# A change to a kernel

A Trainium2 kernel in raw Bass. Each change is traced through the code before it is run; then its result is given, and at the end why.

## The inputs

From the reference program:

~~~python
D_MODEL = 1024
BATCH = 1
SEQ = 256
DEPTH = 2
GRID_W = 64
CTX_LEN = 256
HEAD_DIM = 64
MIX_WIDTH = D_MODEL
RET_WIDTH = MIX_WIDTH // 4
SSD_WIDTH = MIX_WIDTH // 2
NA_WIDTH = MIX_WIDTH - RET_WIDTH - SSD_WIDTH
RET_HEADS = RET_WIDTH // HEAD_DIM
RET_DK = HEAD_DIM
SSD_HEADS = SSD_WIDTH // HEAD_DIM
SSD_HEADDIM = HEAD_DIM
SSD_GROUPS = 2
SSD_STATE = 64
SSD_CONV = 3
NA_HEADS = NA_WIDTH // HEAD_DIM
NA_WIN_ROWS = 8
NA_WIN_COLS = 16
NA_QBLOCK_COLS = 16
NA_KEY_COLS = NA_QBLOCK_COLS + NA_WIN_COLS
SCAN_CHUNK = 128
N_EXPERTS = 16
N_GROUPS = 4
EXPERTS_PER_GROUP = N_EXPERTS // N_GROUPS
TOP_K = 2
D_EXPERT = D_MODEL // 2
ROPE_BASE = 10000.0
EPS = 1e-6
IN_COLS = 4 * RET_WIDTH + 2 * SSD_WIDTH + 2 * SSD_GROUPS * SSD_STATE + 2 * SSD_HEADS + 3 * NA_WIDTH
SSD_XBC = SSD_WIDTH + 2 * SSD_GROUPS * SSD_STATE
SSD_XB = SSD_WIDTH + SSD_GROUPS * SSD_STATE
kernel_name = "hybrid_prefix_retention_ssd_natten_moe"
~~~

The reference program's inputs, by name, type and shape:

~~~text
x: float32 [1, 256, 1024]
c: float32 [1, 1024]
ctx: float32 [1, 256, 1024]
c_ctx: float32 [1024]
w_mod: float32 [2, 1024, 6144]
b_mod: float32 [2, 6144]
norm_mix: float32 [2, 1024]
norm_ffn: float32 [2, 1024]
w_in: float32 [2, 1024, 3088]
w_out: float32 [2, 1024, 1024]
ret_decay_f: float32 [2, 4]
ret_decay_b: float32 [2, 4]
ssd_conv_w: float32 [2, 3, 768]
ssd_conv_b: float32 [2, 768]
ssd_dt_bias_f: float32 [2, 8]
ssd_dt_bias_b: float32 [2, 8]
ssd_a_log_f: float32 [2, 8]
ssd_a_log_b: float32 [2, 8]
ssd_d: float32 [2, 8]
ssd_norm: float32 [2, 512]
na_q_norm: float32 [2, 64]
na_k_norm: float32 [2, 64]
na_rpb: float32 [2, 4, 15, 31]
router_w: float32 [1024, 16]
router_b: float32 [16]
w_gate: float32 [2, 16, 1024, 512]
w_up: float32 [2, 16, 1024, 512]
w_down: float32 [2, 16, 512, 1024]
~~~

## The kernel

This version passes the check below. Parts that the changes do not touch are left out, as marked.

~~~python
from contextlib import ExitStack
import math
import numpy as np
import concourse.bass as bass
from concourse import mybir
F32 = mybir.dt.float32
U32 = mybir.dt.uint32
I32 = mybir.dt.int32
ALU = mybir.AluOpType
ACT = mybir.ActivationFunctionType
AX = mybir.AxisListType
P = 128
D = 1024
KD = D // P
DEPTH = 2
GRID = 64
CTX = 256
SEQ = 256
TOK = CTX + SEQ
NT = TOK // P
# ... lines 21 to 24 left out
NE = 16
# ... lines 26 to 31 left out
CAP = P
# ... lines 33 to 36 left out
C_ID, C_LE, C_GT, C_GE, C_LT, C_ONE, C_DRET, C_FLIP = (P * i for i in range(8))
# ... lines 38 to 40 left out
C_TRI = C_SIN + 128
C_IOTA = C_TRI + 16
C_TOK = C_IOTA + P
C_EXP = C_TOK + 4
N_CONST = C_EXP + NE
# ... lines 46 to 80 left out
def trunk(nc, ins, out):
    x, ctx_in = ins["x"], ins["ctx"]
    es = ExitStack()
    with es:
        sems = {}
        def S(name):
            if name not in sems:
                sems[name] = es.enter_context(nc.semaphore(name))
            return sems[name]
        def per_layer(name, l):
            T = len(tiles(l))
            jobs = in_jobs(l)
# ... lines 93 to 99 stand in the diff
                "vw_dve": 6, "st_pe": 6, "h_dve": 6, "mix_tr": KD, "mixT": KD,
                "diag0": len(segs(l)), "row0": len(segs(l)), "diag1": len(segs(l)), "row1": len(segs(l)),
# ... lines 102 to 115 stand in the diff
        def sb(name, *shape):
            return es.enter_context(nc.sbuf_tensor(name, [P, *shape], F32))
        h = sb("h", NT, D)
        featT = sb("featT", KD, TOK)
        tokA = sb("tokA", NT, D)
        ring = sb("ring", 2, SLOT)
        const = sb("const", N_CONST)
        colp = sb("colp", DEPTH, N_COLP)
        condT = sb("condT", KD, 2)
        silT = sb("silT", KD, 2)
        mod = sb("mod", DEPTH, 48, 2)
        modA = sb("modA", DEPTH, 2, KD, 2)
# ... lines 128 to 138 left out
        def carve(*shape):
            n = int(np.prod(shape))
            at = cursor[0]
            cursor[0] += n
            assert cursor[0] <= ARENA
            v = arena[:, at:at + n]
            if len(shape) == 2:
                v = v.rearrange("p (a b) -> p a b", a=shape[0])
            elif len(shape) == 3:
                v = v.rearrange("p (a b c) -> p a b c", a=shape[0], b=shape[1])
            elif len(shape) == 4:
                v = v.rearrange("p (a b c d) -> p a b c d", a=shape[0], b=shape[1], c=shape[2])
            return v
# ... lines 152 to 188 left out
        grow = carve(2, D)
# ... lines 190 to 202 left out
        EX = carve(288)
# ... lines 204 to 210 left out
        cursor[0] = 0
        slots = [ring[:, 0, :], ring[:, 1, :]] + [carve(SLOT) for _ in range(4)]
# ... lines 213 to 219 stand in the diff
        XT = carve(2, KD, P)
        Yb = carve(2, D)
# ... lines 222 to 227 left out
        chosen = carve(NT * 4, 4)
# ... lines 229 to 231 left out
        tmp16 = carve(NT, NE)
        pos2 = carve(2, NT)
        first2 = carve(2, NT)
        gate2 = carve(2, NT)
# ... lines 236 to 242 stand in the diff
        affT = hs[0:NE, :]
        ps = es.enter_context(nc.psum_tensor("ps", [P, 8, 512], F32))
        ident = const[:, C_ID:C_ID + P]
        LE, GT, GE, LT, ONE = (const[:, c:c + P] for c in (C_LE, C_GT, C_GE, C_LT, C_ONE))
# ... lines 247 to 258 left out
        def heads(ap, n):
            return ap.rearrange("p (a b) -> p a b", a=n)
# ... lines 261 to 271 left out
        def spread(ap, n):
            return ap.unsqueeze(2).to_broadcast([P, ap.shape[1], n])
        def repeat(ap, n):
            return ap.unsqueeze(1).to_broadcast([P, n, ap.shape[1]])
        def tiles(l):
            return list(range(NT)) if l < DEPTH - 1 else [2, 3]
# ... lines 278 to 299 left out
        def segs(l):
            return [0, 1] if l < DEPTH - 1 else [1]
# ... lines 302 to 358 left out
        def sum_order(l):
            T = len(tiles(l))
            return [(n, t) for n in (1, 0) for t in range(T)]
        def backs(l, q, n_round):
            T = len(tiles(l))
            return (n_round * (2 * T // 4) + (q // 4 + 1)) * 16
        def X(name, l):
            return S(f"{name}_{l}")
        def job(r, i, c=0):
            return r * NE + (i * 2 + c)
# ... lines 369 to 378 left out
        def _(sp):
            sp.dma_start(const[:, :], ins["consts"]).then_inc(S("ld_const"), 16)
            sp.dma_start(condT[:, :, :], ins["condT"]).then_inc(S("ld_cond"), 16)
            sp.dma_start(h[:, 0:2, :], ctx_in.rearrange("(t p) d -> p t d", p=P)).then_inc(S("ld_h0"), 16)
            sp.dma_start(h[:, 2:4, :], x.rearrange("(t p) d -> p t d", p=P)).then_inc(S("ld_h1"), 16)
            sp.dma_start(rw[:, :, :], ins["router_w"].rearrange("(k p) e -> p k e", p=P)).then_inc(S("ld_rw"), 16)
            rbt = ins["router_b"]
            sp.dma_start(rb[:, :], bass.AP(rbt.tensor, 0, [[0, P], [1, NE]])).then_inc(S("ld_rb"), 16)
            for l in range(DEPTH):
                sp.dma_start(colp[:, l, :], ins["colp"][l]).then_inc(S("ld_colp"), 16)
            def load_static(piece):
# ... lines 390 to 399 left out
                sp.dma_start(dst, src.rearrange("(k p) c -> p k c", p=P)).then_inc(S(f"piece{k}"), 16)
            def small(l):
                rp = ins["rowp"]
                sp.dma_start(rowp, bass.AP(rp.tensor, l * N_ROWP, [[0, P], [1, N_ROWP]])).then_inc(S("ld_rowp"), 16)
                rpb = ins["na_rpb"]
                for half, dr0 in ((0, 5), (1, 4)):
                    for hd in range(NA_H):
                        base = ((l * NA_H + hd) * 15 + dr0) * 31 + 15 - (GRID - 1)
                        sp.dma_start(bias[64 * half:64 * half + 64, hd, :, :],
                                     bass.AP(rpb.tensor, base, [[1, 64], [31, 6], [1, 64]])
                                     ).then_inc(S("ld_bias"), 16)
            for l in range(DEPTH):
                nt = len(tiles(l))
                mine = [q for q in static_pieces() if l == (max(q[1] - 1, 0) if q[0] == "mod" else q[1])]
                if l > 0:
# ... lines 415 to 421 stand in the diff
                        sp.wait_ge(S(name), upto(name, ll, value))
                    load_static(piece)
                    if l == 0 and m == 4:
                        small(l)
                def load_expert(e, c, j):
# ... lines 427 to 430 left out
                    w = src[l, e] if isinstance(e, int) else src[l, bass.ds(e, 1)].rearrange("o r c -> (o r) c")
                    sp.dma_start(dst, w.rearrange("(k p) c -> p k c", p=P)).then_inc(S(f"slot{slot}"), 16)
                for n in range(N_OUT):
                    name, ll, value = use_of(("out", l, n))
                    sp.wait_ge(S(name), upto(name, ll, value))
                load_expert(0, 0, 0)
                load_expert(0, 0, 1)
                sp.wait_ge(S("na_out"), upto("na_out", l, nt))
                load_expert(0, 0, 2)
                sp.wait_ge(S("zero_pool"), 1)
                sp.dma_start(rows_out[l][NO_ROW:NO_ROW + 1, :].rearrange("o (p c) -> (o p) c", p=P), zero8[:, :]
                             ).then_inc(X("no_row", l), 16)
                first, R = load_rounds(sp, l)
                for c in range(2):
                    sp.wait_ge(S(f"gathered{c}"), first * (NE // 2 * 16) + 16)
                for j in range(3):
                    load_expert(1, 1, j)
                with sp.Fori(first * (NE // 2) + 1, (first + R) * (NE // 2)) as i:
                    for c in range(2):
                        sp.wait_ge(S("up_pe"), job(0, i, c - 1))
                        load_expert((i % (NE // 2)) * 2 + c, c, 0)
# ... lines 452 to 458 stand in the diff
            sp.wait_ge(S("stored"), 16)
        @block.tensor
        def _(pe):
            mm = nc.tensor.matmul
# ... lines 463 to 472 left out
            def mod_unit(l, u):
                n, c = divmod(u * mod_width(l), 512)
                if c == 0:
                    pe.wait_ge(S(f"piece{slot_of(('mod', l, n))}"), landed(("mod", l, n)))
# ... lines 477 to 494 left out
            def norm_transpose(l, which, ts):
                pe.wait_ge(S(which + "_hn"), upto(which + "_hn", l, len(ts)))
                if which == "a":
                    pe.wait_ge(S("mod_evac"), upto("mod_evac", l, 1))
                else:
# ... lines 500 to 512 stand in the diff
                    W = piece(("in", l, p), w)
# ... lines 514 to 521 left out
                    if kind == "f":
                        c = P * (i % 4)
                        lo = 0 if (l < DEPTH - 1 or i != 5) else CTX
# ... lines 525 to 571 left out
            def decay_sums(l):
# ... lines 573 to 577 left out
                mm(ps[:, 4, 192:288], ONE, Aall[:, :, :], start=True, stop=True).then_inc(S("cum_pe"), 1)
# ... lines 579 to 655 left out
            def scan(l):
# ... lines 657 to 660 left out
                mm(ps[:, 6, :], LT, rbk[:, 0:4, :], start=False, stop=True).then_inc(S("seg_pe"), 1)
# ... lines 662 to 664 left out
            def attention(l):
# ... lines 666 to 690 left out
                def values(n):
# ... lines 692 to 695 left out
                    if n % NA_H == 0 and tile >= 2:
                        pe.wait_ge(S("na_out"), upto("na_out", l, tile - 1))
# ... lines 698 to 714 left out
            def output(l):
                ts = tiles(l)
                pe.wait_ge(S("na_out"), upto("na_out", l, len(ts)))
# ... lines 718 to 728 left out
                for half in range(N_OUT):
                    p = ("out", l, half)
                    pe.wait_ge(S(f"piece{slot_of(p)}"), landed(p))
                    for t in ts:
                        if n >= 2:
                            pe.wait_ge(S("res_dve"), upto("res_dve", l, n - 1))
                        for k in range(KD):
                            i = mm(ps[:, 4 + n % 2, :], featT[:, k, P * t:P * t + P], piece(p)[:, k, :],
# ... lines 737 to 739 left out
            def gate_rows(l, which):
                pe.wait_ge(S(f"diag{which}"), upto(f"diag{which}", l, len(segs(l))))
                if which == 1:
                    pe.wait_ge(S("row0"), upto("row0", l, len(segs(l))))
                for seg in segs(l):
                    for hf in range(2):
                        i = mm(ps[:, 2 * seg + hf, :], ONE, diag[:, seg, 512 * hf:512 * hf + 512],
                               start=True, stop=True)
# ... lines 748 to 754 stand in the diff
                    i = mm(ps[0:NE, 0, P * ts[0]:TOK], rw[:, k, :], featT[:, k, P * ts[0]:TOK],
                           start=k == 0, stop=k == KD - 1)
                i.then_inc(S("rt_pe"), 1)
            def turn_affinities(l):
                pe.wait_ge(S("rt_act"), upto("rt_act", l, 1))
                for t in tiles(l):
                    i = tr(ps[:, 1, NE * t:NE * t + NE], affT[:, P * t:P * t + P], ident[0:NE, 0:NE])
                i.then_inc(S("rt_tr"), 1)
            def turn_back(l):
                for k in range(KD):
                    if k == 4:
                        turn_affinities(l)
                    if k >= 4:
                        pe.wait_ge(S("turn_act"), upto("turn_act", l, k - 3))
                    for t in tiles(l):
# ... lines 770 to 784 stand in the diff
                first, R = load_rounds(pe, l)
                def who(r, i, c):
# ... lines 787 to 795 stand in the diff
                    if not (isinstance(i, int) and 2 * i + c == 0):
                        pe.wait_ge(S("xT_act"), job(r, i, c))
# ... lines 798 to 800 left out
                def wide(r, i, c, m):
                    pe.wait_ge(S("xT_act"), job(r, i, c) + 1)
                    if not (isinstance(i, int) and 2 * i + c == 0):
                        pe.wait_ge(S(("hs_act", "hp_dve")[m]), job(r, i, c))
# ... lines 805 to 809 left out
                def turn_h(r, i, c):
                    pe.wait_ge(S("hp_dve"), job(r, i, c) + 1)
                    if not (isinstance(i, int) and 2 * i + c == 0):
                        pe.wait_ge(S("hT_act"), job(r, i, c))
# ... lines 814 to 816 left out
                def down(r, i, c):
                    pe.wait_ge(S("hT_act"), job(r, i, c) + 1)
                    pe.wait_ge(S(f"slot{3 * (c % 2) + 2}"), (r * (NE // 2) + (i + 1 - (c < 0))) * 16)
                    if not (isinstance(i, int) and 2 * i + c == 0):
                        pe.wait_ge(S("y_dve"), job(r, i, c))
# ... lines 822 to 827 left out
                def pair(r, i, first, last):
                    for c in range(2):
# ... lines 830 to 835 left out
                        if not last:
                            who(r, i, c + 2)
                        if not (first and c == 0):
                            down(r, i, c - 1)
                pe.wait_ge(S("row1"), upto("row1", l, len(segs(l))))
                with pe.Fori(0, R) as n_round:
                    r = n_round + first
                    pe.wait_ge(S("round_dve"), r + 1)
                    who(r, 0, 0)
                    who(r, 0, 1)
# ... lines 846 to 853 left out
            for l in range(DEPTH):
# ... lines 855 to 867 left out
        def _(act):
            A = nc.scalar.activation
            chain = [0]
            def link(ins):
                chain[0] += 1
                ins.then_inc(S("act_chain"), 1)
                act.wait_ge(S("act_chain"), chain[0])
            act.wait_ge(S("ld_cond"), 16)
            A(silT[:, :, :], condT[:, :, :], ACT.Silu).then_inc(S("sil"), 1)
            def mod_rows(l, units):
                for u in units:
                    act.wait_ge(S("mod_pe"), upto("mod_pe", l, u + 1))
# ... lines 880 to 892 stand in the diff
                    i.then_inc(S(which + "_evac"), 1)
            def project(l):
# ... lines 895 to 897 left out
                for n, (name, kind, i, eng) in enumerate(jobs):
# ... lines 899 to 902 left out
                    if kind == "f":
                        if l < DEPTH - 1 or i != 5:
                            A(xpad[:, i, :, 1:CTX + 1], heads(bank, 2), ACT.Identity).then_inc(S("in_act"), 1)
                        else:
                            A(xpad[:, i, 1, 1:CTX + 1], bank[:, CTX:TOK], ACT.Identity).then_inc(S("in_act"), 1)
# ... lines 908 to 913 left out
                    else:
                        A(tokA[:, i, 256:768], bank, ACT.Silu).then_inc(S("in_act"), 1)
# ... lines 916 to 946 left out
            def softplus(l):
                act.wait_ge(S("ld_rowp"), upto("ld_rowp", l, 16))
                A(nA[:, :, :], heads(rowp[:, R_DEC:R_DEC + 24], 2), ACT.Exp).then_inc(S("nA_act"), 1)
# ... lines 950 to 952 left out
            def scan(l):
# ... lines 954 to 957 left out
                A(Eret[:, :, :], heads(ps[:, 6, :], 4), ACT.Exp).then_inc(S("e_act"), 1)
                for n in range(len(STATE_STEPS)):
                    mod_rows(l + 1, mod_at(l + 1, "state", n))
                def decays(n):
# ... lines 962 to 965 left out
                    A(E[:, :, :], heads(flat(6, 1024), SSD_H), ACT.Exp).then_inc(S("e_act"), 1)
# ... lines 967 to 970 left out
                for n in range(len(ts)):
# ... lines 972 to 975 left out
                    A(heads(sq, 2), ssd(line(y2), HD), ACT.Square,
                      accum_out=stat[:, 8 + n:9 + n]).then_inc(S("yss_act"), 1)
# ... lines 978 to 989 left out
            def mixT(l):
                ts = tiles(l)
                lo, hi = P * ts[0], P * ts[-1] + P
                for k in range(KD):
                    act.wait_ge(S("mix_tr"), upto("mix_tr", l, k + 1))
                    A(featT[:, k, lo:hi], ps[:, 6 + k % 2, lo:hi], ACT.Identity).then_inc(S("mixT"), 1)
            def gate_rows(l, which):
                act.wait_ge(S(f"row{which}_pe"), upto(f"row{which}_pe", l, 1))
                for seg in segs(l):
                    A(grow[:, seg, :], flat(2 * seg, 1024), ACT.Identity).then_inc(S(f"row{which}"), 1)
            def affinities(l):
                ts = tiles(l)
                act.wait_ge(S("rt_pe"), upto("rt_pe", l, 1))
                A(affT[:, P * ts[0]:TOK], ps[0:NE, 0, P * ts[0]:TOK], ACT.Sigmoid).then_inc(S("rt_act"), 1)
            def turn_back(l):
                ts = tiles(l)
                act.wait_ge(S("f_tr"), upto("f_tr", l, KD))
                for k in range(KD):
                    act.wait_ge(S("turn_pe"), upto("turn_pe", l, k + 1))
                    A(tokA[:, ts[0]:NT, P * k:P * k + P], heads(ps[:, 4 + k % 4, :], NT)[:, ts[0]:NT, :],
                      ACT.Identity).then_inc(S("turn_act"), 1)
                act.wait_ge(S("turn_act"), upto("turn_act", l, KD))
                act.dma_start(rows_in[l].rearrange("(t p) d -> p t d", p=P), tokA[:, ts[0]:NT, :]
                              ).then_inc(S("f_stored"), 16)
            def experts(l):
                first, R = load_rounds(act, l)
                def turned_x(r, i, c):
                    act.wait_ge(S("xT_pe"), job(r, i, c) + 1)
                    if not (isinstance(i, int) and 2 * i + c < 2):
                        act.wait_ge(S("up_pe"), job(r, i, c) - 1)
                    A(XT[:, c % 2, :, :], heads(flat(5, 1024), KD), ACT.Identity).then_inc(S("xT_act"), 1)
                def silu(r, i, c):
                    act.wait_ge(S("gate_pe"), job(r, i, c) + 1)
                    if not (isinstance(i, int) and 2 * i + c == 0):
                        act.wait_ge(S("hp_dve"), job(r, i, c))
                    A(hs, ps[:, 0, :], ACT.Silu).then_inc(S("hs_act"), 1)
                def turned_h(r, i, c):
                    act.wait_ge(S("hT_pe"), job(r, i, c) + 1)
                    if not (isinstance(i, int) and 2 * i + c == 0):
                        act.wait_ge(S("dn_pe"), job(r, i, c))
                    A(hT[:, :, :], heads(ps[:, 2, :], 4), ACT.Identity).then_inc(S("hT_act"), 1)
                def store(r, i, c):
                    act.wait_ge(S("y_dve"), job(r, i, c) + 1)
# ... lines 1033 to 1045 left out
                with act.Fori(0, R) as n_round:
                    r = n_round + first
# ... lines 1048 to 1054 left out
                    store(r, NE // 2 - 1, 1)
            for l in range(DEPTH):
# ... lines 1057 to 1064 stand in the diff
                norm_evac(l, "a", range(NT))
                project(l)
# ... lines 1067 to 1081 left out
        def _(dve):
            V = nc.vector
            chain = [0]
            def link(ins):
                chain[0] += 1
                ins.then_inc(S("dve_chain"), 1)
                dve.wait_ge(S("dve_chain"), chain[0])
# ... lines 1089 to 1091 left out
            def modulation(l):
                dve.wait_ge(S("ld_colp"), 16 * DEPTH)
# ... lines 1094 to 1096 left out
                for m, c in ((0, L_NMIX), (1, L_NFFN)):
                    i = V.scalar_tensor_tensor(modA[:, l, m, :, :], mod[:, l, 24 * m + 8:24 * m + 16, :], 1.0,
                                               spread(colp[:, l, c:c + 8], 2), ALU.add, ALU.mult)
                i.then_inc(S("modA"), 1)
            def norm_rows(l, which, ts):
                n = len(ts)
                a = slice(ts[0], ts[0] + n)
                dve.wait_ge(S(which + "_sq"), upto(which + "_sq", l, n))
                V.tensor_scalar(stat2[:, a], stat[:, a], 1.0 / D, EPS, ALU.mult, ALU.add
                                ).then_inc(S(which + "_ms"), 1)
                dve.wait_ge(S(which + "_rs"), upto(which + "_rs", l, 1))
# ... lines 1108 to 1113 stand in the diff
                    if eng != "D":
                        continue
                    dve.wait_ge(S("in_pe"), upto("in_pe", l, n + 1))
                    bank = ps[:, n % 4, :]
                    if kind == "dt":
                        dve.wait_ge(S("ld_rowp"), upto("ld_rowp", l, 16))
                        V.tensor_tensor(dtr.rearrange("p (t d) h -> p t (d h)", t=NT), heads(bank[:, 0:64], NT),
                                        repeat(rowp[:, R_DTB:R_DTB + 16], NT), ALU.add).then_inc(S("in_dve"), 1)
# ... lines 1122 to 1165 left out
            def log_decays(l):
# ... lines 1167 to 1175 left out
                V.tensor_tensor(Aall.rearrange("p (t d) h -> p t (d h)", t=NT),
                                DTX.rearrange("p (t d) h -> p t (d h)", t=NT),
                                repeat(nA.rearrange("p d h -> p (d h)"), NT), ALU.mult).then_inc(S("loga"), 1)
# ... lines 1179 to 1188 left out
            def chunk_weights(l):
# ... lines 1190 to 1193 left out
                T = heads(EX[:, 192:288], 2 * NT)
# ... lines 1195 to 1245 left out
            def scan_tail(l, n):
# ... lines 1247 to 1270 left out
                dve.wait_ge(S("yss_act"), upto("yss_act", l, n + 1))
                V.tensor_scalar(stat2[:, 20:21], stat[:, 8 + n:9 + n], 1.0 / (SSD_H * HD), EPS, ALU.mult, ALU.add
                                ).then_inc(S("gn_ms"), 1)
                dve.wait_ge(S("gn_rs"), upto("gn_rs", l, n + 1))
# ... lines 1275 to 1288 left out
            def attention(l):
# ... lines 1290 to 1306 left out
                def normalise(tile):
# ... lines 1308 to 1313 left out
                    o.then_inc(S("na_out"), 1)
# ... lines 1315 to 1323 left out
            def gate_diag(l, which):
                for seg in segs(l):
                    c = 24 * which + 16
                    V.tensor_tensor(heads(diag[:, seg, :], KD), repeat(ident, KD),
                                    spread(mod[:, l, c:c + 8, seg], P), ALU.mult).then_inc(S(f"diag{which}"), 1)
            def residual(l):
                dve.wait_ge(S("row0"), upto("row0", l, len(segs(l))))
# ... lines 1331 to 1340 left out
            def route(l):
                ts = tiles(l)
                T = len(ts)
                t0 = ts[0]
                dve.wait_ge(S("ld_rb"), 16)
                dve.wait_ge(S("rt_tr"), upto("rt_tr", l, 1))
# ... lines 1347 to 1375 left out
                rank(s4, 4 * T, cn)
                link(V.tensor_scalar(cn, cn, 1.5, None, ALU.is_lt))
                after(V.tensor_tensor(cn, cn, spread(d, 4), ALU.mult), "chosen_dve", l, 1)
                ga = gates[:, t0:NT, :]
                link(V.tensor_tensor(ga, af, cn.rearrange("p (t g) e -> p t (g e)", t=T), ALU.mult))
                link(V.tensor_reduce(rsum[:, t0:NT], ga, AX.X, ALU.add))
                link(V.reciprocal(rsum[:, t0:NT], rsum[:, t0:NT]))
                link(V.tensor_tensor(ga, ga, spread(rsum[:, t0:NT], NE), ALU.mult))
            def assign(l):
                ts = tiles(l)
                T, t0 = len(ts), ts[0]
# ... lines 1387 to 1399 stand in the diff
                dve.wait_ge(S("rounds_dve"), upto("rounds_dve", l, 1))
            def experts(l):
                ts = tiles(l)
                T, t0 = len(ts), ts[0]
                first, R = load_rounds(dve, l)
                def slots_of(r, i, c):
                    e = i * 2 + c
# ... lines 1407 to 1414 stand in the diff
                        dve.wait_ge(S(f"gathered{c % 2}"), (r * (NE // 2) + (i + c // 2)) * 16)
                    V.tensor_copy(slot_i[:, c % 2:c % 2 + 1], ps[:, 7, 0:1]).then_inc(S("who_dve"), 1)
                def product(r, i, c):
                    dve.wait_ge(S("hs_act"), job(r, i, c) + 1)
                    dve.wait_ge(S("up_pe"), job(r, i, c) + 1)
                    if not (isinstance(i, int) and 2 * i + c == 0):
                        dve.wait_ge(S("hT_pe"), job(r, i, c))
                    V.tensor_tensor(hp, hs, ps[:, 1, :], ALU.mult).then_inc(S("hp_dve"), 1)
                def result(r, i, c):
                    dve.wait_ge(S("dn_pe"), job(r, i, c) + 1)
                    if not (isinstance(i, int) and 2 * i + c < 2):
# ... lines 1426 to 1436 left out
                def rows_of_round(r):
# ... lines 1438 to 1444 left out
                    pl, pk, tm = place[:, t0:NT, :], pick[:, t0:NT, :], tmp16[:, t0:NT, :]
# ... lines 1446 to 1449 left out
                    for n in range(2):
# ... lines 1451 to 1454 left out
                        step(V.tensor_tensor(tm, pk, pl, ALU.mult))
                        step(V.tensor_reduce(pos2[:, n, t0:NT], tm, AX.X, ALU.add))
                        step(V.tensor_tensor(tm, pk, gates[:, t0:NT, :], ALU.mult))
                        step(V.tensor_reduce(gate2[:, n, t0:NT], tm, AX.X, ALU.add))
                    p, f, w, m = (v[:, :, t0:NT] for v in (pos2, first2, row2, inround))
                    step(V.tensor_scalar(w, p, float(CAP), None, ALU.is_lt))
                    step(V.tensor_scalar(m, p, 0.0, None, ALU.is_ge))
                    step(V.tensor_tensor(m, m, w, ALU.mult))
                    step(V.scalar_tensor_tensor(w, p, -float(NO_ROW), f, ALU.add, ALU.add))
                    step(V.tensor_tensor(w, w, m, ALU.mult))
                    step(V.tensor_scalar(w, w, float(NO_ROW), None, ALU.add))
# ... lines 1466 to 1485 stand in the diff
                    V.tensor_scalar(pl, pl, -float(CAP), None, ALU.add).then_inc(S("round_dve"), 1)
                    dve.wait_ge(S("round_dve"), r + 1)
# ... lines 1488 to 1492 left out
                    pair(r, 0, True, False)
                    with dve.Fori(1, NE // 2 - 1) as i:
# ... lines 1495 to 1508 stand in the diff
                gate_diag(l, 0)
                if l + 1 < DEPTH:
# ... lines 1511 to 1516 stand in the diff
        @block.gpsimd
        def _(pool):
            G = nc.gpsimd
            chain = [0]
            def link(ins):
                chain[0] += 1
                ins.then_inc(S("pool_chain"), 1)
                pool.wait_ge(S("pool_chain"), chain[0])
            def rsqrt(v, n):
                return G.tensor_tensor(v, v, pw[:, 0:n], ALU.pow)
            def rope(l):
                for n, t in enumerate((2, 3)):
# ... lines 1529 to 1540 left out
                    G.tensor_tensor(v, a, b, ALU.add).then_inc(S("rope"), 1)
# ... lines 1542 to 1569 left out
            def scan_tail(l, n):
# ... lines 1571 to 1573 left out
                G.tensor_tensor(dx.rearrange("p (g h) c -> p g h c", g=2),
                                ssd(XV[:, t, :], HD).rearrange("p g (h c) -> p g h c", h=4),
                                spread2(heads(rowp[:, R_D:R_D + SSD_H], 2), HD), ALU.mult).then_inc(S("dx_pool"), 1)
                pool.wait_ge(S("gn_ms"), upto("gn_ms", l, n + 1))
                rsqrt(stat2[:, 16:21], 5).then_inc(S("gn_rs"), 1)
            def experts(l):
                ts = tiles(l)
                T, t0 = len(ts), ts[0]
# ... lines 1582 to 1584 left out
                def gather(r, i, c):
                    pool.wait_ge(S("who_dve"), job(r, i, c) + 1)
                    if not isinstance(i, int):
                        pool.wait_ge(S("xT_pe"), job(r, i, c) - 1)
                    step_on()
# ... lines 1590 to 1595 stand in the diff
                    pool.wait_ge(S("round_dve"), r + 1)
                    for c in range(2):
# ... lines 1598 to 1602 left out
                    pool.wait_ge(S("up_pe"), job(r, NE // 2))
                    for c in range(2):
                        pool.wait_ge(S(f"stored{c}"), (r + 1) * (NE // 2) * 16)
                    step_on()
# ... lines 1607 to 1624 stand in the diff
                pool.wait_ge(S("a_ms"), upto("a_ms", l, 1))
                rsqrt(stat2[:, 0:NT], NT).then_inc(S("a_rs"), 1)
                rope(l)
                pool.wait_ge(S("na_ms"), upto("na_ms", l, 1))
                G.tensor_tensor(rs[:, :, 4:8], rs[:, :, 4:8], pw[:, 0:16].rearrange("p (a b) -> p a b", a=NT), ALU.pow)
                G.tensor_tensor(rs[:, ts[0]:NT, 0:4], rs[:, ts[0]:NT, 0:4],
# ... lines 1631 to 1644 left out
def _layout(i):
# ... lines 1646 to 1648 left out
    col = lambda v: v.reshape(v.shape[0], -1, P).transpose(0, 2, 1)
# ... lines 1650 to 1676 left out
~~~

## The check

Each version is built for the chip and then run in the instruction-level simulator with its race detector on. The run must end, and the outputs must be finite and agree with the reference within bounds. A version can fail by a data race, a semaphore race, a deadlock, NaN or inf, wrong values, a read of memory that it has not written, or a refusal by the build. The simulator fills memory that was never written with NaN and refuses most reads of bytes that still belong to an earlier tile.

## Change 1, to the kernel above

~~~diff
--- before.py
+++ after.py
@@ -93,7 +93,7 @@
             a, d = emptied(jobs, len(jobs))
             table = {
                 "mod_pe": mod_units(l), "mod_row": mod_units(l), "in_pe": len(jobs), "in_act": a, "in_dve": d, "out_pe": N_OUT * T, "res_dve": N_OUT * T,
-                "a_sq": NT, "a_hn": NT, "a_tr": KD, "a_evac": KD, "f_sq": T, "f_hn": T, "f_tr": KD, "f_evac": KD,
+                "a_sq": NT, "a_hn": NT, "a_tr": KD, "a_evac": KD // 2, "a_evac_dve": KD // 2, "f_sq": T, "f_hn": T, "f_tr": KD, "f_evac": KD // 2, "f_evac_dve": KD // 2,
                 "conv_dve": 6, "conv_act": 6, "x_tr": 5, "x_evac": 5, "ret_tr": NT, "ret_evac": NT, "rope": 2,
                 "na_sq": NT, "na_ss": NT, "na_norm": NT, "naT_tr": NT, "naT_evac": NT,
                 "rf_dve": T + 1, "rb_pool": T + 1, "seg_pe": T + 1, "e_act": T + 1,
@@ -102,14 +102,14 @@
                 "ld_rowp": 16, "ld_bias": 16 * 2 * NA_H,
             }
             table.update(dict.fromkeys(("sc_pe", "sl_dve", "mret_dve", "v_pool", "y_pe", "comb_dve", "dx_pool", "yz_dve",
-                                        "yss_act", "gn_ms", "gn_rs", "na_out"), T))
+                                        "yss_act", "gn_ms", "gn_rs", "na_out", "ffn_dve", "h_end"), T))
             table.update(dict.fromkeys(("mf_dve", "mb_pool", "diag_pe"), 2 * T))
             table.update(dict.fromkeys(("s_pe", "mx_dve", "p_act", "pt_pe", "pt_dve", "pv_pe"), NA_H * T))
             table.update({"turn_pe": KD, "turn_act": KD, "f_stored": 16, "chosen_dve": 1, "pos_pe": 1, "rounds_dve": 1,
                           "route_dve": 1})
             table.update(dict.fromkeys(("mod_turned", "mod_evac", "modA", "a_ms", "a_rs", "f_ms", "f_rs", "pad_zero", "na_ms", "na_rs",
                                         "dt_abs", "dt_ln", "nA_act", "loga", "cum_pe", "ex_act", "bias_dve", "row0_pe",
-                                        "row1_pe", "rt_pe", "rt_act", "rt_tr", "h_end"), 1))
+                                        "row1_pe", "rt_pe", "rt_act", "rt_tr", "acc_zero"), 1))
             return table[name]
         def upto(name, l, n):
             return n + sum(per_layer(name, m) for m in range(l))
@@ -213,7 +213,8 @@
         hs = carve(FE)
         hp = carve(FE)
         hT = carve(4, P)
-        onehot = carve(2, NT, P)
+        onehot = carve(NT, P)
+        owner = carve(2, P)
         Xg = carve(1, D)
         assert cursor[0] <= at_gate
         cursor[0] = at_gate + 4 * D
@@ -236,7 +237,6 @@
         row2 = carve(2, NT)
         inround = carve(2, NT)
         row_i = carve(2, NT).bitcast(U32)
-        count = carve(NE)
         few = carve(4)
         gathered = [Xg[:, 0, :], diag[:, 0, :]]
         back = [gathered[0], diag[:, 1, :], Yb[:, 0, :], XT[:, 0, :, :].rearrange("p k c -> p (k c)")]
@@ -415,7 +415,7 @@
                     sp.wait_ge(S("up_pe"), (first + R) * NE)
                 for m, piece in enumerate(mine):
                     if l > 0 and m == 2:
-                        sp.wait_ge(S("h_end"), upto("h_end", l - 1, 1))
+                        sp.wait_ge(S("h_end"), upto("h_end", l - 1, len(tiles(l - 1))))
                         small(l)
                     if before(piece) is not None and not (l > 0 and m < 2):
                         name, ll, value = use_of(before(piece))
@@ -452,7 +452,7 @@
                         load_expert((i % (NE // 2)) * 2 + c, c, 1)
                         sp.wait_ge(S("dn_pe"), job(0, i, c - 1))
                         load_expert((i % (NE // 2)) * 2 + c, c, 2)
-            sp.wait_ge(S("h_end"), upto("h_end", DEPTH - 1, 1))
+            sp.wait_ge(S("h_end"), upto("h_end", DEPTH - 1, 2))
             for l in range(DEPTH):
                 sp.wait_ge(X("no_row", l), 16)
             sp.dma_start(out.rearrange("(t p) d -> p t d", p=P), h[:, 2:4, :]).then_inc(S("stored"), 16)
@@ -500,13 +500,15 @@
                     pe.wait_ge(S("row1"), upto("row1", l, len(segs(l))))
                 for k in range(KD):
                     if k >= 4:
-                        pe.wait_ge(S(which + "_evac"), upto(which + "_evac", l, k - 3))
+                        name = which + ("_evac" if k % 2 == 0 else "_evac_dve")
+                        pe.wait_ge(S(name), upto(name, l, (k - 4) // 2 + 1))
                     for j, t in enumerate(ts):
                         i = tr(ps[:, 1 + k % 4, P * t:P * t + P], tokA[:, t, P * k:P * k + P], ident)
                     i.then_inc(S(which + "_tr"), 1)
             def project(l):
                 jobs = in_jobs(l)
-                pe.wait_ge(S("a_evac"), upto("a_evac", l, KD))
+                pe.wait_ge(S("a_evac"), upto("a_evac", l, KD // 2))
+                pe.wait_ge(S("a_evac_dve"), upto("a_evac_dve", l, KD // 2))
                 for n, (name, kind, i, _) in enumerate(jobs):
                     p = [q[0] for q in IN_PIECES].index(name)
                     w = IN_PIECES[p][2]
@@ -748,7 +750,8 @@
                 i.then_inc(S(f"row{which}_pe"), 1)
             def router(l):
                 ts = tiles(l)
-                pe.wait_ge(S("f_evac"), upto("f_evac", l, KD))
+                pe.wait_ge(S("f_evac"), upto("f_evac", l, KD // 2))
+                pe.wait_ge(S("f_evac_dve"), upto("f_evac_dve", l, KD // 2))
                 pe.wait_ge(S("ld_rw"), 16)
                 pe.wait_ge(S("row1"), upto("row1", l, len(segs(l))))
                 for k in range(KD):
@@ -770,15 +773,10 @@
                         i = tr(ps[:, 4 + k % 4, P * t:P * t + P], featT[:, k, P * t:P * t + P], ident)
                     i.then_inc(S("turn_pe"), 1)
             def places(l):
-                ts = tiles(l)
                 pe.wait_ge(S("chosen_dve"), upto("chosen_dve", l, 1))
-                of = lambda t: chosen[:, 4 * (t - ts[0]):4 * (t - ts[0]) + 4, :]
-                for t in ts:
-                    for u in range(ts[0], t + 1):
-                        mm(ps[:, 3, NE * t:NE * t + NE], ONE if u < t else LT, of(u), start=u == ts[0], stop=u == t)
-                for t in ts:
-                    i = mm(ps[:, 2, 0:NE], ONE, of(t), start=t == ts[0], stop=t == ts[-1])
-                i.then_inc(S("pos_pe"), 1)
+                n = NE * len(tiles(l))
+                mm(ps[:, 3, 0:n], LT, chosen[:, 0:4 * len(tiles(l)), :], start=True, stop=True)
+                mm(ps[:, 2, 0:n], ONE, chosen[:, 0:4 * len(tiles(l)), :], start=True, stop=True).then_inc(S("pos_pe"), 1)
             def experts(l):
                 ts = tiles(l)
                 T = len(ts)
@@ -787,9 +785,7 @@
                     pe.wait_ge(S("onehot_dve"), job(r, i, c) + 1)
                     if not (isinstance(i, int) and 2 * i + c == 0):
                         pe.wait_ge(S("who_dve"), job(r, i, c))
-                    for n in range(T):
-                        o = mm(ps[:, 7, 0:1], onehot[:, c % 2, n, :], const[:, C_TOK + n:C_TOK + n + 1],
-                               start=n == 0, stop=n == T - 1)
+                    o = mm(ps[:, 7, 0:1], owner[:, c % 2, :], ONE[:, 0:1], start=True, stop=True)
                     o.then_inc(S("who_pe"), 1)
                 def turn_x(r, i, c):
                     pe.wait_ge(S(f"gathered{c % 2}"), (r * (NE // 2) + (i + c // 2) + 1) * 16)
@@ -880,13 +876,15 @@
                     A(mod_copy(l, u), mod_row(l, u), ACT.Identity).then_inc(S("mod_row"), 1)
             def square_rows(l, which, ts):
                 for t in ts:
+                    if which == "a" and l > 0:
+                        act.wait_ge(S("h_end"), upto("h_end", l - 1, t + 1))
                     A(tokA[:, t, :], h[:, t, :], ACT.Square, accum_out=stat[:, t:t + 1]).then_inc(S(which + "_sq"), 1)
             def norm_evac(l, which, ts):
                 m = 0 if which == "a" else 1
                 act.wait_ge(S("modA"), upto("modA", l, 1))
-                for k in range(0, KD):
+                for k in range(0, KD, 2):
                     act.wait_ge(S(which + "_tr"), upto(which + "_tr", l, k + 1))
-                    for n, seg in enumerate((segs(l) if which == 'f' else [0, 1])):
+                    for seg in (segs(l) if which == 'f' else [0, 1]):
                         c = slice(CTX * seg, CTX * seg + CTX)
                         i = A(featT[:, k, c], ps[:, 1 + k % 4, c], ACT.Identity,
                               scale=modA[:, l, m, k, seg:seg + 1], bias=mod[:, l, 24 * m + k, seg:seg + 1])
@@ -1057,8 +1055,6 @@
                 if l == 0:
                     act.wait_ge(S("ld_h0"), 16)
                     act.wait_ge(S("ld_h1"), 16)
-                else:
-                    act.wait_ge(S("h_end"), upto("h_end", l - 1, 1))
                 square_rows(l, "a", range(NT))
                 if l == 0:
                     mod_rows(0, range(mod_units(0)))
@@ -1108,6 +1104,16 @@
                 for t in ts:
                     V.tensor_scalar(tokA[:, t, :], h[:, t, :], stat2[:, t:t + 1], None, ALU.mult
                                     ).then_inc(S(which + "_hn"), 1)
+            def norm_evac(l, which):
+                m = 0 if which == "a" else 1
+                dve.wait_ge(S("modA"), upto("modA", l, 1))
+                for k in range(1, KD, 2):
+                    dve.wait_ge(S(which + "_tr"), upto(which + "_tr", l, k + 1))
+                    for seg in (segs(l) if which == "f" else [0, 1]):
+                        c = slice(CTX * seg, CTX * seg + CTX)
+                        i = V.tensor_scalar(featT[:, k, c], ps[:, 1 + k % 4, c], modA[:, l, m, k, seg:seg + 1],
+                                            mod[:, l, 24 * m + k, seg:seg + 1], ALU.mult, ALU.add)
+                    i.then_inc(S(which + "_evac_dve"), 1)
             def project(l):
                 jobs = in_jobs(l)
                 for n, (name, kind, i, eng) in enumerate(jobs):
@@ -1387,13 +1393,18 @@
                 ch = chosen[:, 0:4 * T, :].rearrange("p (t g) e -> p t (g e)", t=T)
                 pl, pk, tm = place[:, t0:NT, :], pick[:, t0:NT, :], tmp16[:, t0:NT, :]
                 dve.wait_ge(S("pos_pe"), upto("pos_pe", l, 1))
-                link(V.tensor_copy(count, ps[:, 2, 0:NE]))
+                sums = tmp16[:, 0:T, :]
+                link(V.tensor_copy(sums, heads(ps[:, 2, 0:NE * T], T)))
+                for n in range(1, T):
+                    link(V.tensor_tensor(sums[:, n, :], sums[:, n, :], sums[:, n - 1, :], ALU.add))
+                count = sums[:, T - 1, :]
                 link(V.tensor_reduce(few[:, 0:1], count, AX.X, ALU.max))
                 link(V.tensor_scalar(few[:, 1:2], few[:, 0:1], float(CAP), 1.0, ALU.is_gt, ALU.add))
                 for n in range(2, T):
                     link(V.tensor_scalar(few[:, 2:3], few[:, 0:1], float(n * CAP), None, ALU.is_gt))
                     link(V.tensor_tensor(few[:, 1:2], few[:, 1:2], few[:, 2:3], ALU.add))
-                link(V.tensor_scalar(pl, heads(ps[:, 3, NE * t0:NE * NT], T), float(CAP + 4096), None, ALU.add))
+                link(V.tensor_scalar(pl, heads(ps[:, 3, 0:NE * T], T), float(CAP + 4096), None, ALU.add))
+                link(V.tensor_tensor(pl[:, 1:T, :], pl[:, 1:T, :], sums[:, 0:T - 1, :], ALU.add))
                 link(V.tensor_tensor(pl, pl, ch, ALU.mult))
                 link(V.tensor_scalar(pl, pl, -4096.0, None, ALU.add))
                 V.tensor_copy(rounds[:, l:l + 1], few[:, 1:2]).then_inc(S("rounds_dve"), 1)
@@ -1407,8 +1418,17 @@
                     if not (isinstance(i, int) and e < 2):
                         dve.wait_ge(S("who_pe"), job(r, i, c) - 1)
                     col = place[:, t0:NT, e:e + 1] if isinstance(e, int) else place[:, t0:NT, bass.ds(e, 1)]
-                    V.tensor_tensor(onehot[:, c % 2, 0:T, :], repeat(const[:, C_IOTA:C_IOTA + P], T),
-                                    col.to_broadcast([P, T, P]), ALU.is_equal).then_inc(S("onehot_dve"), 1)
+                    hot = onehot[:, 0:T, :]
+                    if not (isinstance(i, int) and e < 1):
+                        dve.wait_ge(S("onehot_dve"), job(r, i, c))
+                    V.tensor_tensor(hot, repeat(const[:, C_IOTA:C_IOTA + P], T),
+                                    col.to_broadcast([P, T, P]), ALU.is_equal).then_inc(S("hot_steps"), 1)
+                    dve.wait_ge(S("hot_steps"), job(r, i, c) * 2 + 1)
+                    V.tensor_tensor(hot, hot, spread(const[:, C_TOK:C_TOK + T], P), ALU.mult
+                                    ).then_inc(S("hot_steps"), 1)
+                    dve.wait_ge(S("hot_steps"), job(r, i, c) * 2 + 2)
+                    V.tensor_reduce(owner[:, c % 2, :], hot.rearrange("p t s -> p s t"), AX.X, ALU.add
+                                    ).then_inc(S("onehot_dve"), 1)
                 def who(r, i, c):
                     dve.wait_ge(S("who_pe"), job(r, i, c) + 1)
                     if not (isinstance(i, int) and 2 * i + c < 2):
@@ -1466,20 +1486,14 @@
                     assert counted[0] == STEPS
                     V.tensor_copy(row_i[:, :, t0:NT], w).then_inc(S("row_dve"), 1)
                 def add_rows(n_round, lo, hi):
-                    done = n_round * (4 * T)
                     for q in range(lo, hi):
                         n, t = sum_order(l)[q]
                         dve.wait_ge(X(f"back{q % 4}", l), backs(l, q, n_round))
-                        if q > 0:
-                            dve.wait_ge(X("acc_dve", l), done + 2 * q)
+                        if q >= T:
+                            dve.wait_ge(X("acc_dve", l), n_round * (2 * T) + (q - T + 1))
                         V.scalar_tensor_tensor(tokA[:, t0 + t, :], back[q % 4], gate2[:, n, t0 + t:t0 + t + 1],
-                                               grow[:, (t0 + t) // 2, :], ALU.mult, ALU.mult
-                                               ).then_inc(X("acc_dve", l), 1)
-                        dve.wait_ge(X("acc_dve", l), done + 2 * q + 1)
-                        V.tensor_tensor(h[:, t0 + t, :], h[:, t0 + t, :], tokA[:, t0 + t, :], ALU.add
-                                        ).then_inc(X("acc_dve", l), 1)
+                                               tokA[:, t0 + t, :], ALU.mult, ALU.add).then_inc(X("acc_dve", l), 1)
                 dve.wait_ge(S("row1"), upto("row1", l, len(segs(l))))
-                dve.wait_ge(S("f_stored"), upto("f_stored", l, 16))
                 with dve.Fori(0, R) as n_round:
                     r = n_round + first
                     pl = place[:, t0:NT, :]
@@ -1495,14 +1509,18 @@
                         pair(r, i, False, False)
                     pair(r, NE // 2 - 1, False, True)
                     result(r, NE // 2 - 1, 1)
+                    dve.wait_ge(S("acc_zero"), upto("acc_zero", l, 1))
                     add_rows(n_round, 0, 2 * T)
-                    dve.wait_ge(X("acc_dve", l), n_round * (4 * T) + 4 * T)
-                V.tensor_copy(few[:, 3:4], few[:, 0:1]).then_inc(S("h_end"), 1)
+                    dve.wait_ge(X("acc_dve", l), n_round * (2 * T) + 2 * T)
+                for t in ts:
+                    V.tensor_tensor(tokA[:, t, :], tokA[:, t, :], grow[:, t // 2, :], ALU.mult
+                                    ).then_inc(S("ffn_dve"), 1)
             dve.wait_ge(S("ld_const"), 16)
             for l in range(DEPTH):
                 if l == 0:
                     modulation(0)
                 norm_rows(l, "a", range(NT))
+                norm_evac(l, "a")
                 project(l)
                 scan(l)
                 attention(l)
@@ -1511,6 +1529,7 @@
                     modulation(l + 1)
                 residual(l)
                 norm_rows(l, "f", tiles(l))
+                norm_evac(l, "f")
                 route(l)
                 assign(l)
                 experts(l)
@@ -1590,6 +1609,7 @@
                     G.indirect_dma_start(gathered[c], None, rows_in[l], bass.IndirectOffsetOnAxis(slot_i[:, c:c + 1], 0)
                                          ).then_inc(S(f"gathered{c}"), 16)
                 pool.wait_ge(S("f_stored"), upto("f_stored", l, 16))
+                G.memset(tokA[:, t0:NT, :], 0.0).then_inc(S("acc_zero"), 1)
                 pool.wait_ge(S("row1_pe"), upto("row1_pe", l, 1))
                 with pool.Fori(0, R) as n_round:
                     r = n_round + first
@@ -1607,18 +1627,21 @@
                     pool.wait_ge(X("no_row", l), 16)
                     for q, (n, t) in enumerate(sum_order(l)):
                         if q >= 4:
-                            pool.wait_ge(X("acc_dve", l), n_round * (4 * T) + (2 * (q - 4) + 1))
+                            pool.wait_ge(X("acc_dve", l), n_round * (2 * T) + (q - 3))
                             step_on()
                         G.indirect_dma_start(back[q % 4], None, rows_out[l],
                                              bass.IndirectOffsetOnAxis(row_i[:, n, t0 + t:t0 + t + 1], 0)
                                              ).then_inc(X(f"back{q % 4}", l), 16)
+                for n, t in enumerate(ts):
+                    pool.wait_ge(S("ffn_dve"), upto("ffn_dve", l, n + 1))
+                    G.tensor_tensor(h[:, t, :], h[:, t, :], tokA[:, t, :], ALU.add).then_inc(S("h_end"), 1)
             G.memset(zero8[:, :], 0.0).then_inc(S("zero_pool"), 1)
             link(G.memset(pw[:, :], -0.5))
             pool.wait_ge(S("ld_const"), 16)
             for l in range(DEPTH):
                 ts = tiles(l)
                 if l > 0:
-                    pool.wait_ge(S("h_end"), upto("h_end", l - 1, 1))
+                    pool.wait_ge(S("h_end"), upto("h_end", l - 1, len(tiles(l - 1))))
                 for c in (0, CTX + 1):
                     i = G.memset(xpad[:, :, :, c:c + 1], 0.0)
                 i.then_inc(S("pad_zero"), 1)
~~~

### Trace

1. Hunks in order.
- Table: `a_evac`/`f_evac` halve to KD//2. `a_evac_dve`, `f_evac_dve`, `ffn_dve`, `acc_zero` are new, and `h_end` becomes T.
- Carves: `onehot` (NT,P), new `owner` (2,P), `count` gone.
- SP: three `h_end` values.
- PE: norm transpose, project and router waits; `places` becomes two matmuls into banks 3 and 2; `who` becomes one matmul into bank 7.
- ACT: squares wait `h_end` per tile; evacuates even k.
- DVE: evacuates odd k; prefix sums in `tmp16`; `slots_of` in three ops with `hot_steps`; accumulates in `tokA`, then multiplies by `grow`.
- Pool: memset of `tokA`, `acc_dve` counts, final add into `h`.

2. Evacuation banks. `1 + k % 4` gives ACT k=0,2,4,6 banks 1,3,1,3 and DVE k=1,3,5,7 banks 2,4,2,4. Two engines sharing a bank would collide, as the Trainium skill's PSUM page states; here the banks are disjoint. PE reuse: k=4 waits `_evac` 1 (k=0), k=5 `_evac_dve` 1 (k=1), k=6 `_evac` 2, k=7 `_evac_dve` 2. Each names the last reader of its bank. `project` and `router` wait for both at 4.

3. Operands of the DVE evacuation. `modA` and `mod` are [P,1] fp32 pointer scalars, the input is PSUM fp32, the output SBUF. `ALU.mult, ALU.add` matches scale and bias. The wait `S("modA")` covers `modA`. The `mod` shift column is written elsewhere, but PE's "a" transposes wait `mod_evac` before `a_tr`, and DVE waits `a_tr`; the "f" pass comes later. For l=1 "f", `segs` is [1], columns 256:512, which tiles 2 and 3 wrote.

4. Does DVE block ahead of something PE needs? PE's "f" transposes wait `row1`, and ACT's `row1` needs `diag1` from DVE. The call to `gate_diag(l, 1)` is left out. The printed start of `route` waits `rt_tr`, which follows `router`, which waits `row1`. So in the passing code the call precedes that wait; `norm_rows` ends without it, hence it lies in or before `residual`. The new `norm_evac(l, "f")` comes after, so no cycle arises. In "a", DVE has issued all `a_hn` first, and PE needs nothing more of DVE until `a_evac_dve`.

5. featT WAR. Odd k are now written by DVE. Earlier readers are PE matmuls, which complete in program order before the transposes that raise `f_tr` or `a_tr`. The ACT `mixT` writes reach DVE through PE's output work.

6. `places`. T=4: n=64, moving `chosen[:, 0:16, :]`, 64 elements per partition, (t,e) order, one fp32 bank each. T=2: n=32. Bank 3 holds ranks within each tile, bank 2 totals. DVE copies totals and prefixes n=1..3 with `link` after each. `pl[:, 1:T]` adds `sums[:, 0:T-1]`, so tile 3 gets totals 0+1+2, as the old ONE matmuls gave. `count = sums[:, T-1]` is the grand total. Unchosen entries: (x)*0-4096. Values stay exact in fp32. The read `ps[:, 3, 0:NE*T]` follows the new local columns also at t0=2.

7. `tmp16` lifetime. `sums` is last read by the linked `pl` add; `rows_of_round` overwrites it later on the same engine. No other printed name uses those bytes at this time.

8. `slots_of`. Job 0: equal raises `hot_steps` to 1, wait 1; multiply to 2, wait 2; reduce raises `onehot_dve` to 1. Job 1 waits `onehot_dve` 1, then hot values 3 and 4. Job 15: 31, 32. Round r=1, job 16: e=0 skips the `onehot_dve` wait, but DVE's `who` of round 0 waited `who_pe`, and PE had waited `onehot_dve` for every job, so the reduce is complete. The DVE self-ordering through semaphores is needed, and present.

9. `owner[:, c % 2]` reuse. Job j waits `who_pe` >= j-1, so job j-2 is consumed. At e<2 of a later round, the last `who` calls waited all sixteen. PE computes the sum over p of owner[p,s]*1 with `ONE[:, 0:1]`; owner holds the sum over t of hot*C_TOK, so the slot gets the same token number. Operands are fp32 [128,128] and [128,1]. Empty slots give 0, as before.

10. Accumulator start. Pool waits `f_stored`, memsets `tokA[:, t0:NT]`, raises `acc_zero`; DVE waits it before `add_rows`. That also replaces the removed DVE `f_stored` wait: the DMA source read has ended before any overwrite. ACT's writes of `tokA` in `turn_back` precede that DMA through `turn_act`.

11. `add_rows`, T=4. q=0..3 touch distinct tiles. q=4 (n=0,t=0) waits base+1, q=7 base+4; base = 8*n_round. The round ends at base+8. Pool q=4 waits base+1, meaning q=0 consumed `back[0]`; q=7 base+4. For T=2, q=2 waits base+1 and q=3 base+2; Pool never enters `q >= 4`. Later rounds start behind `round_dve`, raised after DVE's wait for the total. Formula: back*gate2+tokA, then times grow; distributing the gate row is algebraically the old sum.

12. Final adds. DVE waited the total before the `grow` multiply. Pool waits `ffn_dve` n+1, then adds into `h`. Earlier readers and writers of `h` (ACT squares, DVE residual and norm) precede through DVE. The operands are SBUF, legal for Pool. `grow` was multiplying in `add_rows` before and lies in the region beginning at `at_gate`; the next ACT write of it is far behind `h_end`.

13. `h_end` users. Layer 0 gives 4, layer 1 gives 2, total 6. ACT layer 1 tile t waits t+1: tile 0 squares overwrite `tokA[0]` only after Pool's add 0 read it. SP waits 4, finally 4+2=6, covering both output tiles. Pool waits 4 before the pad memset. DVE norm rows follow `a_sq`, hence all four adds. Increments are from one strict FIFO queue.

14. Space. Onehot plus owner is 512+256 against 1024 words, so `Xg` moves down by 256 words inside the expert area; `count` frees 16. No growth. Five semaphores are added; the total cannot be formed from printed lines.

15. Weighing: the riskiest new access is DVE overwriting `tokA` with Pool's memset and the store behind it, closed by `dve.wait_ge(S("acc_zero"), ...)` after Pool's `f_stored` wait. Second is the blocked DVE before `f_tr`, closed by the placement argued in step 4. The remaining uncertainty is an unseen user of the halved counts. The forecast is that the version passes.

Verdict before the run: it passes the check (chance of passing: 84 in 100).

### Result

The version failed with a data race.

~~~text
PsumBankConflict: PSUM bank conflict (core 0): PE WRITE(ps) and the earlier Activation READ(ps) both use PSUM bank 7, partitions 0-31, and nothing orders them: the earlier instruction is Activation instruction #176 and engine PE is only synchronized with Activation instructions through #172.
Prior Instruction I-4065 : ACT Activation wait:S[turn_pe]>=8 out=[dt.float32@tokA_set+896:[[4096, 128], [1024, 4], [1, 128]]] in=[dt.float32@ps_set+3584:[[4096, 128], [1, 512]], 0, 1, 0] func=ActivationFunctionType.Identity  update:S[turn_act]++1
Current Instruction I-2084 :  PE Matmult wait:S[onehot_dve]>=R[PE_tmp_2081] out=[dt.float32@ps_set+3584:[[4096, 128], [1, 1]]] in=[dt.float32@const_set+640:[[1508, 128], [1, 1]], dt.float32@arena_set+18432:[[30368, 128], [1, 128]]] start_tensor_calc=True stop_tensor_calc=True tile_size=(128, 128) tile_position=(0, 0)  update:S[who_pe]++1
~~~

## Trying a fix

The message says that PE's first `who` matmul writes PSUM bank 7 while ACT's `turn_back` read of that bank at k=7 is unordered before it. `turn_back` on PE waits `turn_act` only up to k-3, so 4 for k=7, which covers the ACT copies of k=0 to 3. `who` waits `onehot_dve`, raised by DVE. In the passing kernel DVE first waited `f_stored`, whose store ACT issues after `turn_act` reaches KD, and that carried the copies to PE. The change deleted that wait. `acc_zero` is waited only before `add_rows`, too late for the first `who`. A repair must order all eight copies before job 0. A PE wait on `turn_act` would also do; the deleted DVE line is taken because it restores every order it carried.

~~~diff
--- before.py
+++ after.py
@@ -1495,4 +1495,5 @@
                                                tokA[:, t0 + t, :], ALU.mult, ALU.add).then_inc(X("acc_dve", l), 1)
                 dve.wait_ge(S("row1"), upto("row1", l, len(segs(l))))
+                dve.wait_ge(S("f_stored"), upto("f_stored", l, 16))
                 with dve.Fori(0, R) as n_round:
                     r = n_round + first
~~~

The first `onehot_dve` of each layer now follows `f_stored`, hence all KD `turn_act` increments, so the bank 7 write is ordered behind its reader in both layers. The later expert banks follow the gathers, which Pool already starts after `f_stored`. The wait needs nothing from DVE's expert code, so no cycle is added, and no count or space changes. What remains is a second fault in the shifted arena or in `hot_steps`, which the recount does not show. Chance of passing: 86 in 100.

The patched version passed the check.

The run confirms that restoring the wait clears the race; the patched version was not run on a chip. The patch cures the fault but adds more order than needed: only ACT's reads of bank 7 had to precede `who`, while DVE now also waits for the store. It gives up the overlap of DVE's first round work with those copies and that store, and one removed line of the change. A PE wait on `turn_act` at KD would order less.

## Why change 1 failed

The deciding rule comes from the message: two engines must not use one bank and quadrant with nothing ordering them; the Trainium skill's PSUM page says that they must not use it at once.

Before the change, DVE's wait on `f_stored` ahead of its round loop protected the matmul, because the DVE counts that PE waits for then stood behind ACT's last copy. On a chip an overlap raises `PSUM_COLLISION` and can corrupt the read. Nothing printed forbids an overlap, though `who` comes after long DVE work.

The trace in hindsight. Step 10 went wrong. It says that the DVE wait on `acc_zero` "also replaces the removed DVE `f_stored` wait". Only the `tokA` bytes were checked. It was assumed that the old wait protected nothing else, and that a wait after the expert pairs covers the same span as one before the loop.

Step 9 examined `who` for the `owner` buffer and the arithmetic but never asked who last read bank 7. No step compared that bank with `ps[:, 4 + k % 4, :]`; step 2 covered only banks 1 to 4.

Step 15 repeated the closure of step 10, which holds for the `tokA` bytes alone. The remaining uncertainty it named, an unseen user of the halved counts, played no part in the reported failure, and the patched version passes with those counts unchanged. Step 1 also miscounted: the diff changes two `h_end` waits on SP, and the others it changes are on ACT and on Pool; this had no part in the failure.

To carry over. When a wait is removed or moved later past a loop, list what its engine signals in between, and check every engine that relied on those signals for order, including its next access to each PSUM bank another engine last used.
